# A change to a kernel

A Trainium2 kernel in Tile. Each change is traced through the code before it is run; then its result is given, and at the end why.

## The inputs

From the reference program:

~~~python
D_MODEL = 1024
BATCH = 1
SEQ = 2048
DEPTH = 1
HEAD_DIM = 64
MIX_WIDTH = D_MODEL
FOX_HEADS = (MIX_WIDTH // 2) // HEAD_DIM
SWA_Q_HEADS = (MIX_WIDTH // 2) // HEAD_DIM
SWA_KV_HEADS = 2
SWA_GROUP = SWA_Q_HEADS // SWA_KV_HEADS
WINDOW = 128
Q_BLOCK = 128
ROPE_THETA = 10000.0
RMS_EPS = 1e-6
FOX_W = FOX_HEADS * HEAD_DIM
SWA_W = SWA_Q_HEADS * HEAD_DIM
SWA_KV_W = SWA_KV_HEADS * HEAD_DIM
IN_SIZES = (FOX_W, FOX_W, FOX_W, FOX_HEADS, FOX_W, SWA_W, SWA_KV_W, SWA_KV_W, SWA_W)
IN_WIDTH = FOX_W * 4 + FOX_HEADS + SWA_W * 2 + SWA_KV_W * 2
kernel_name = "hybrid_fox_swa_sink_parallel_heads"
_drawn_inputs = setup_inputs
def setup_inputs(seed: int = 0) -> dict:
    key = jax.random.key(seed)
    ks = jax.random.split(key, 12)
    x = jax.random.normal(ks[0], (BATCH, SEQ, D_MODEL), jnp.float32)
    c = jax.random.normal(ks[1], (BATCH, D_MODEL), jnp.float32)
    positions = jnp.broadcast_to(jnp.arange(SEQ, dtype=jnp.int32)[None, :], (BATCH, SEQ))
    w_ada = jax.random.normal(ks[2], (DEPTH, D_MODEL, 3 * D_MODEL), jnp.float32) * (0.5 * D_MODEL ** -0.5)
    b_ada = jax.random.normal(ks[3], (DEPTH, 3 * D_MODEL), jnp.float32) * 0.02
    g_pre = 1.0 + 0.1 * jax.random.normal(ks[4], (DEPTH, D_MODEL), jnp.float32)
    w_in = jax.random.normal(ks[5], (DEPTH, D_MODEL, IN_WIDTH), jnp.float32) * D_MODEL ** -0.5
    b_fgate = jax.random.uniform(ks[6], (DEPTH, FOX_HEADS), jnp.float32, 1.0, 4.0)
    sinks = jax.random.normal(ks[7], (DEPTH, SWA_Q_HEADS), jnp.float32)
    w_out = jax.random.normal(ks[8], (DEPTH, MIX_WIDTH, D_MODEL), jnp.float32) * MIX_WIDTH ** -0.5
    g_post = 1.0 + 0.1 * jax.random.normal(ks[9], (DEPTH, D_MODEL), jnp.float32)
    return {"x": x, "c": c, "positions": positions, "w_ada": w_ada, "b_ada": b_ada,
            "g_pre": g_pre, "w_in": w_in, "b_fgate": b_fgate, "sinks": sinks,
            "w_out": w_out, "g_post": g_post}
def setup_inputs(seed=0):
    import zlib
    import numpy as np
    out = dict(_drawn_inputs(seed))
    spreads = {}
    factors = {'sinks': 8.0}
    for name, (base, spread) in spreads.items():
        noise = np.random.default_rng([zlib.crc32(name.encode()), seed]).standard_normal(out[name].shape)
        drawn = base * np.exp(spread * noise) if base else spread * noise
        out[name] = __import__('jax').numpy.asarray(drawn.astype(out[name].dtype))
    for name, factor in factors.items():
        out[name] = (out[name] * factor).astype(out[name].dtype)
    return out
~~~

## The kernel

This version passes the check below. Parts that the changes do not touch are left out, as marked.

~~~python
import math
from contextlib import ExitStack
import concourse.bass as bass
import concourse.tile as tile
from concourse import mybir
from concourse.bass_isa import ReduceOp
from concourse.masks import make_identity
from concourse._compat import with_exitstack
F32 = mybir.dt.float32
F16 = mybir.dt.float16
BF16 = mybir.dt.bfloat16
I16 = mybir.dt.int16
I32 = mybir.dt.int32
AF = mybir.ActivationFunctionType
ALU = mybir.AluOpType
AX = mybir.AxisListType
P = 128
S = 2048
D = 1024
KT = D // P
NB = S // P
CH = 512
NCH = S // CH
HALF = 1024
EPS = 1e-6
PS_SCALE = 2.0 ** -25
NEG = -1.0e30
LOWEST = -3.0e38
VB = P + 8
LIFT = 10.0 * math.log(2.0)
LIFT_A = 3.0 * math.log(2.0)
XA, XB, XC = 2.0 ** 15, 2.0 ** 6, 2.0 ** -5
XM, XR, VW = 66, 69, 129
LW = 72
TWO_PI = 2.0 * math.pi
OFF_QA, OFF_KA, OFF_VA, OFF_FA, OFF_ZA = 0, 512, 1024, 1536, 1544
OFF_QB, OFF_KB, OFF_VB, OFF_ZB = 2056, 2568, 2696, 2824
# ... lines 38 to 54 left out
):
    nc = tc.nc
    V, A, G, PE, SP = nc.vector, nc.scalar, nc.gpsimd, nc.tensor, nc.sync
    xs, os_ = x[0], out[0]
    w_ada0, w_in0, w_out0 = w_ada[0], w_in[0], w_out[0]
    DRAM = bass.MemoryType.DRAM
    PSUM = bass.MemoryType.PSUM
    dram = ctx.enter_context(tc.tile_pool(name="dram", bufs=1, space=DRAM))
    bkx = ExitStack()
    ps_bk = bkx.enter_context(tc.tile_pool(name="ps_bk", bufs=1, space=PSUM, reuse_waits="tile"))
    psx = ExitStack()
    ps_x = psx.enter_context(tc.tile_pool(name="ps_x", bufs=5, space=PSUM, reuse_waits="tile"))
    const = ctx.enter_context(tc.tile_pool(name="const", bufs=1))
    small = ctx.enter_context(tc.tile_pool(name="small", bufs=4))
    o_d = [dram.tile([CH, D], F32, name="o_d0")] + [dram.tile([4, 2, P, D], F16, name=f"o_d{t}") for t in range(1, NCH)]
    z_d = dram.tile([KT, P, S], F32, name="z_d")
    mx_d = [dram.tile([P, 1], F32, name=f"mx_d{n}") for n in range(3)]
    def sm(n, tag):
        return small.tile([P, n], F32, tag=tag, name=tag)
    def pow2_floor(dst, src, bits_tag):
        t = sm(1, bits_tag)
        V.tensor_scalar(t[:], src, 1.0e-30, None, op0=ALU.max)
        V.tensor_scalar(dst.bitcast(I32), t[:].bitcast(I32), 0x7F800000, None, op0=ALU.bitwise_and)
    def rsqrt_mean(dst, ss, n, eng=None):
        for _ in rsqrt_parts(dst, ss, n, eng=eng):
            pass
    def rsqrt_parts(dst, ss, n, more=None, eng=None):
        W = eng or V
        v = sm(n, "rs_v")
        if more is None:
            V.tensor_scalar(v[:], ss, -0.5 / D, -0.5 * EPS, op0=ALU.mult, op1=ALU.add)
        else:
            V.scalar_tensor_tensor(v[:], ss, -0.5 / D, more, op0=ALU.mult, op1=ALU.add)
        y = sm(n, "rs_y")
        h = small.tile([P, n], I32, tag="rs_h", name="rs_h")
        V.tensor_scalar(h[:], v[:].bitcast(I32), 1, 0x3FFFFFFF, op0=ALU.logical_shift_right, op1=ALU.bitwise_and)
        V.tensor_scalar(y[:].bitcast(I32), h[:], -1, 0x5F3759DF - (1 << 22), op0=ALU.mult, op1=ALU.add)
        for it in range(3):
            yield
            t = sm(n, "rs_t")
            if n == 1:
                W.scalar_tensor_tensor(t[:], y[:], y[:], v[:], op0=ALU.mult, op1=ALU.mult)
            else:
                W.tensor_tensor(t[:], y[:], y[:], op=ALU.mult)
                W.tensor_tensor(t[:], t[:], v[:], op=ALU.mult)
            y2 = dst if it == 2 else sm(n, "rs_y")
            if eng is None:
                V.scalar_tensor_tensor(y2[:], t[:], 1.5, y[:], op0=ALU.add, op1=ALU.mult)
            else:
                W.tensor_scalar(t[:], t[:], 1.5, None, op0=ALU.add)
                W.tensor_tensor(y2[:], t[:], y[:], op=ALU.mult)
            y = y2
    def root_scale(dst, ss):
        h = small.tile([P, 1], I32, tag="rs_h", name="sc_h")
        V.tensor_scalar(h[:], ss.bitcast(I32), 1, None, op0=ALU.logical_shift_right)
        V.tensor_scalar(dst.bitcast(I32), h[:], -1, 0x5F3759DF + (15 << 23), op0=ALU.mult, op1=ALU.add)
    right = ExitStack()
    hpx = ExitStack()
    hlate = ctx.enter_context(tc.tile_pool(name="hlate", bufs=1))
    hpool = hpx.enter_context(tc.tile_pool(name="hpool", bufs=1))
    wpool = right.enter_context(tc.tile_pool(name="wpool", bufs=2, side="right"))
    wpq = right.enter_context(tc.tile_pool(name="wpq", bufs=1, side="right"))
    mxp = right.enter_context(tc.tile_pool(name="mxp", bufs=3, side="right"))
    early = ExitStack()
    def early_pool(name, bufs):
        return early.enter_context(tc.tile_pool(name=name, bufs=bufs, side="right", reuse_waits="tile"))
    xin, hst, vbw = early_pool("xin", 4), early_pool("hst", 3), early_pool("vbw", 1)
    trig = early_pool("trig", 1)
    swx = ExitStack()
    swc = swx.enter_context(tc.tile_pool(name="swc", bufs=1))
    hT = [(hpool if i < 2 else hlate).tile([P, 2, KT, CH], F16, name=f"hT{i}") for i in range(NCH)]
    cosT = swc.tile([P, S], F32, name="cosT")
    sinT = swc.tile([P, S], F32, name="sinT")
    pH = const.tile([P, 1], F32, name="pH")
    Gp = const.tile([P, KT], F32, name="Gp")
    Shp = const.tile([P, KT], F32, name="Shp")
    ident = const.tile([P, P], F32, name="ident")
    identb = const.tile([P, P], BF16, name="identb")
    identh = const.tile([P, P], F16, name="identh")
    dmaskT = const.tile([P, P], BF16, name="dmaskT")
    lift = const.tile([P, 1], F32, name="lift")
    pfl = const.tile([P, 1], F32, name="pfl")
    csum = const.tile([P, 8, NB], F32, name="csum")
    dmask = const.tile([P, P], BF16, name="dmask")
    triu = const.tile([P, P], F32, name="triu")
    ones = const.tile([P, P], F32, name="ones")
    sil = const.tile([P, KT], F32, name="sil")
    kf = const.tile([P, 1], F32, name="kf")
    mxs = const.tile([P, 3], F32, name="mxs")
    bfg = const.tile([P, 8], F32, name="bfg")
    snk = const.tile([P, 8], F32, name="snk")
    fac8 = const.tile([P, KT], F32, name="fac8")
    wrt = const.tile([P, 1], F32, name="wrt")
    wsc = const.tile([P, KT], F32, name="wsc")
    ysc = const.tile([P, 1], F32, name="ysc")
    dgz = trig.tile([P, P], F32, name="dgz")
    def kappa(pw, name):
        kap = const.tile([P, 1], F32, name=f"kap_{name}")
        V.tensor_scalar(kap[:], pw[:], pH[:], 0.125, op0=ALU.mult, op1=ALU.mult)
        return kap
    bk = [ps_bk.tile([P, CH], F32, name=f"bk{n}") for n in range(3)]
    held, order_ = set(), [0, 1, 2]
    def bank(hold=False):
        n = next(n for n in order_ if n not in held)
        order_.remove(n)
        order_.append(n)
        if hold:
            held.add(n)
        return n
    def release(n):
        held.discard(n)
        order_.remove(n)
        order_.append(n)
    late = []
    def after(n, f):
        late.append([n, f])
    def tick():
        now = [f for n, f in late if n <= 1]
        late[:] = [[n - 1, f] for n, f in late if n > 1]
        for f in now:
            f()
# ... lines 176 to 178 left out
    def w_load(key, pieces, eng=None):
        raw = wpool.tile([P, KT, P], F32, tag="wraw", name=f"wr_{key}")
        o = 0
        for col0, n in pieces:
            (eng or G).dma_start(raw[:, :, o:o + n], w_in0[:, col0:col0 + n].rearrange("(k p) n -> p k n", p=P))
            o += n
        wq[key] = [raw]
    def w_load_kv():
        raw = vbw.tile([P, KT, P + VB], F32, tag="wraw", name="wr_kv")
        for o, col0, n in ((0, OFF_KB, 2 * P), (2 * P, OFF_FA, 8)):
            G.dma_start(raw[:, :, o:o + n], w_in0[:, col0:col0 + n].rearrange("(k p) n -> p k n", p=P))
        wq["kb"], wq["vb"] = [raw[:, :, 0:P]], [raw[:, :, P:]]
    def w_max(key):
        mx = sm(1, "w_mx")
        V.tensor_reduce(mx[:], wq[key][0][:], axis=AX.XY, op=ALU.max, apply_absolute_value=True)
        md = mx_d[len(kaps_seen) % 3]
        kaps_seen.append(key)
        G.dma_start(md[:], mx[:])
        wq[key].append(md)
    def w_back(key):
        mxr = mxp.tile([P, P], F32, tag="mxr", name="mxr")
        G.dma_start(mxr[:], wq[key].pop().rearrange("p o -> (p o)").partition_broadcast(P))
        wq[key].append(mxr)
# ... lines 202 to 217 left out
    def w_high(key):
# ... lines 219 to 221 left out
        if key[:2] == "va":
            j = int(key[2:])
            if j % 2 == 0:
                wv[j // 2] = fx["wv"].tile([P, 2, KT, 2 * P], F16, tag="whl", name=f"wh_va{j}")
            whl = wv[j // 2][:, :, :, (j % 2) * P:(j % 2 + 1) * P]
        else:
            whl = pool.tile([P, 2, KT, width], F16, tag="whl", name=f"wh_{key}")
        A.activation(whl[:, 0], raw[:], AF.Identity, scale=sw[:])
        wq[key].append(whl)
    def w_low(key, part, parts=2):
        raw, pw, sw, whl = wq[key]
        ks = slice(KT * part // parts, KT * (part + 1) // parts)
        V.scalar_tensor_tensor(whl[:, 1, ks], raw[:, ks], sw[:], whl[:, 0, ks], op0=ALU.mult, op1=ALU.subtract)
        if part == parts - 1:
            wq[key] = whl
            pws[key] = pw
    def w_split(key):
        w_scale(key)
        w_high(key)
        w_low(key, 0, 1)
    def o_store(on, pool, ci, rows_, cols_, eng, lag):
        if ci == 0:
            eng.dma_start(o_d[0][rows_, cols_].rearrange("(u p) c -> p u c", p=P), on)
            return
        u0, u1 = rows_.start // P, rows_.stop // P
        oh = pool.tile([P, u1 - u0, 2, on.shape[-1]], F16, tag="oh", name="oh")
        def low():
            V.tensor_tensor(oh[:, :, 1], on, oh[:, :, 0], op=ALU.subtract)
            eng.dma_start(o_d[ci][u0:u1, :, :, cols_].rearrange("u n p c -> p (u n) c"),
                          oh[:].rearrange("p u n c -> p (u n) c"))
        after(lag, lambda: A.activation(oh[:, :, 0], on, AF.Copy))
        after(lag + 1, low)
# ... lines 254 to 256 left out
    def col(name):
        return const.tile([P, 1], F32, name=name)
    def w_done(key):
# ... lines 260 to 267 left out
        elif kind == "qb":
# ... lines 269 to 273 left out
            snd[key] = const.tile([P, 2], F32, name=f"snd_{key}")
# ... lines 275 to 284 left out
    def pieces(key):
        kind, j = key[:2], int(key[2:] or 0)
        if kind == "qk":
            return [(OFF_QA + j * 64, 64), (OFF_KA + j * 64, 64)]
        return [({"qb": OFF_QB, "va": OFF_VA, "za": OFF_ZA, "zb": OFF_ZB}[kind] + j * P, P)]
    def proj_units(key, ci, evac):
        st_ = {}
        def unit(k):
            if k == 0:
                st_[0] = bank(True)
            whl, ps = wq[key], bk[st_[0]][:]
            for n, (a, b) in enumerate(((0, 0), (0, 1), (1, 0))):
                PE.matmul(ps, whl[:, a, k, :], hT[ci][:, b, k, :],
                          start=(k == 0 and n == 0), stop=(k == KT - 1 and n == 2))
            if k == KT - 1:
                evac(ps, lambda: release(st_[0]))
        return [lambda k=k: unit(k) for k in range(KT)]
# ... lines 302 to 317 left out
                def low():
                    for t in range(2):
                        V.scalar_tensor_tensor(lo[:, t], pv4[:, t], PS_SCALE, hi[:, t],
                                               op0=ALU.mult, op1=ALU.subtract)
                    release(st_[m])
                after(2, low)
        return [lambda n=n: unit(n) for n in range(16)]
    def evac_z(kt, key, ci):
        def evac(ps, free):
            t = op_.tile([P, CH], F32, tag="tz", name="tz")
            def mul():
                V.scalar_tensor_tensor(t[:], t[:], 1.0, ps, op0=ALU.add, op1=ALU.mult)
                free()
                G.dma_start(z_d[kt, :, ci * CH:(ci + 1) * CH], t[:])
            after(1, lambda: A.activation(t[:], ps, AF.Tanh, scale=czs[key][:]))
            after(2, mul)
        return evac
    xt, rstd, xlate = {}, {}, {}
    def load_x(t):
        if t // 4 == 1:
            xt[t] = hT[3][:, (t % 4) // 2, 4 * (t % 2):4 * (t % 2) + 4, :].rearrange("p k n -> p (k n)").bitcast(F32)
        else:
            xt[t] = (xlate["pool"] if t >= 12 else xin).tile([P, D], F32, tag="xt", name=f"xt{t}")[:]
        SP.dma_start(xt[t], xs[t * P:(t + 1) * P, :])
    def squares(ci, us=range(4), eng=None):
        if ci not in rstd:
            rstd[ci] = sm(4, "ss"), sm(4, "rst")
        for u in us:
            junk = hst.tile([P, D], BF16, tag="junk", name="junk", bufs=1)
            x_, sum_ = xt[ci * 4 + u], rstd[ci][0][:, u:u + 1]
            if eng is None:
                A.activation(junk[:], x_, AF.Square, accum_out=sum_)
            else:
                eng.scalar_tensor_tensor(junk[:], x_, 1.0, x_, op0=ALU.mult, op1=ALU.mult, accum_out=sum_)
    def root(ci):
        ss, rst = rstd[ci]
        rsqrt_mean(rst, ss[:], 4, G if ci else None)
    def normal(ci, us=range(4)):
        for u in us:
            t, r = ci * 4 + u, rstd[ci][1][:, u:u + 1]
            if ci == 0:
                A.activation(xt[t], xt[t], AF.Copy, scale=r)
            else:
                V.tensor_scalar(xt[t], xt[t], r, None, op0=ALU.mult)
    def turn(ci, k, px=None):
        px = px or ps_x.tile([P, CH], F32, tag="x", name="px")
        for u in range(4):
            PE.transpose(px[:, u * P:(u + 1) * P], xt[ci * 4 + u][:, k * P:(k + 1) * P], ident[:])
        hf = hst.tile([P, CH], F32, tag="hf", name="hf")
        hi, lo = hT[ci][:, 0, k, :], hT[ci][:, 1, k, :]
        def scaled():
            for dst in ([hi] if k % 2 == 0 else []) + [hf[:]]:
                A.activation(dst, px[:], AF.Identity, scale=Gp[:, k:k + 1], bias=Shp[:, k:k + 1])
        def split():
            if k % 2:
                V.tensor_copy(hi, hf[:])
            V.tensor_tensor(lo, hf[:], hi, op=ALU.subtract)
        return scaled, split
    def turn_x(ci, k):
        scaled, split = turn(ci, k)
        after(1, scaled)
        after(2, split)
    def spread(g):
        gr, gc = slice(32 * g, 32 * g + 32), slice(g * CH, (g + 1) * CH)
        for r in range(4):
            rr = slice(32 * r, 32 * r + 32)
            SP.dma_start(cosT[rr, gc], cs_[gr, :])
            SP.dma_start(sinT[rr, gc], (sp_ if r % 2 else sn_)[gr, :])
    start = ExitStack()
    st = start.enter_context(tc.tile_pool(name="start", bufs=1, reuse_waits="tile"))
    wad = start.enter_context(tc.tile_pool(name="wad", bufs=8, reuse_waits="tile"))
    with tc.manual_schedule():
        rows = st.tile([32, P], F32, name="rows")
        rowc = st.tile([KT + 1, P], F32, name="rowc")
        posi = st.tile([4, CH], I32, name="posi")
        posf = st.tile([4, CH], F32, name="posf")
        sel = st.tile([4, 4, 32], F32, name="sel")
        V.memset(ones[:], 1.0)
        V.memset(lift[:], LIFT_A)
        SP.dma_start(rowc[0:KT], c[0].rearrange("(k p) -> k p", p=P))
        SP.dma_start(rowc[KT:KT + 1], inv_freq.rearrange("p o -> o p"))
        SP.dma_start(posi[:], positions[0].rearrange("(g n) -> g n", g=4))
        wa = {}
        def load_ada(half, k):
            wa[half, k] = wad.tile([P, D], F32, tag="wa", name=f"wa{half}{k}")
            SP.dma_start(wa[half, k][:], w_ada0[k * P:(k + 1) * P, half * D:(half + 1) * D])
        A.dma_start(rows[0:8], g_pre[0].rearrange("(k p) -> k p", p=P))
        A.dma_start(rows[8:32], b_ada[0].rearrange("(k p) -> k p", p=P))
        for k in range(KT):
            load_ada(1, k)
        for t in range(2):
            load_x(t)
        make_identity(nc, ident)
        w_load_kv()
        G.dma_start(snk[:], sinks[0].partition_broadcast(P))
        G.dma_start(bfg[:], b_fgate[0].partition_broadcast(P))
        V.tensor_copy(identb[:], ident[:])
        V.tensor_copy(identh[:], ident[:])
        PE.transpose(bk[0][:, 0:KT + 1], rowc[:], ident[0:KT + 1, 0:KT + 1])
        colc = st.tile([P, KT + 1], F32, name="colc")
        cols = st.tile([P, 32], F32, name="cols")
        V.tensor_copy(sel[:], ident[0:4, 0:4].unsqueeze(2).broadcast_to([4, 4, 32]))
        V.tensor_copy(colc[:], bk[0][:, 0:KT + 1])
        th = st.tile([P, KT], F32, name="th")
        A.activation(th[:], colc[:, 0:8], AF.Tanh, scale=0.5)
        hc = st.tile([P, KT], F32, name="hc")
        V.tensor_scalar(hc[:], colc[:, 0:8], 0.5, None, op0=ALU.mult)
        V.tensor_copy(posf[:], posi[:])
        V.scalar_tensor_tensor(sil[:], th[:], 1.0, hc[:], op0=ALU.add, op1=ALU.mult)
        PE.matmul(bk[1][:], sel[:].rearrange("g a b -> g (a b)"), posf[:], start=True, stop=True)
        silb = st.tile([P, KT, P], F32, name="silb")
        V.tensor_copy(silb[:], sil[:].unsqueeze(2).broadcast_to([P, KT, P]))
        pm = {1: [ps_x.tile([P, CH], F32, tag="x", name="pm") for _ in range(2)], 0: [bk[1], bk[2]]}
        acc = [wpool.tile([P, D], F32, tag="wraw", name="acc0"), st.tile([P, D], F32, name="acc1")]
        def ada_mm(half, lhsT, rows_, begin, end):
            for n in range(2):
                PE.matmul(pm[half][n][:], lhsT, rows_[:, n * CH:(n + 1) * CH], start=begin, stop=end)
        def ada_pe(half, k, begin=False, end=False):
            ada_mm(half, silb[:, k, :], wa[half, k], begin, end)
        ada_pe(1, 0, True)
        PE.transpose(bk[2][:, 0:4 * KT], rows[:], ident[0:32, 0:32])
        def ada_dve(half, k, first_, parts=1):
            for n in range(parts):
                cc = slice(n * D // parts, (n + 1) * D // parts)
                if first_:
                    V.tensor_scalar(acc[half][:, cc], wa[half, k][:, cc], sil[:, k:k + 1], None, op0=ALU.mult)
                else:
                    V.scalar_tensor_tensor(acc[half][:, cc], wa[half, k][:, cc], sil[:, k:k + 1], acc[half][:, cc],
                                           op0=ALU.mult, op1=ALU.add)
        def ada_sum(half, end):
            ada_mm(half, ones[:], acc[half], False, end)
        def ada_col(half, dst):
            for k in range(KT):
                V.scalar_tensor_tensor(acc[half][:, k * P:(k + 1) * P], pm[half][k // 4][:, (k % 4) * P:(k % 4 + 1) * P],
                                       1.0, ident[:], op0=ALU.mult, op1=ALU.mult, accum_out=dst[:, k:k + 1])
        zero = st.tile([P, P], F32, name="zero")
        V.memset(zero[:], 0.0)
        dm32 = st.tile([P, P], F32, name="dm32")
        G.affine_select(dm32[:], zero[:], [[-1, P]], ALU.is_ge, NEG, base=0, channel_multiplier=1)
        dm32t = st.tile([P, P], F32, name="dm32t")
        G.affine_select(dm32t[:], zero[:], [[1, P]], ALU.is_ge, NEG, base=0, channel_multiplier=-1)
        G.affine_select(triu[:], ones[:], [[1, P]], ALU.is_ge, 0.0, base=0, channel_multiplier=-1)
        ang = st.tile([P, CH], F32, name="ang")
        kh = st.tile([P, CH], F32, name="kh")
        kl = st.tile([P, CH], F32, name="kl")
        V.tensor_scalar(ang[:], bk[1][:], colc[:, KT:KT + 1], None, op0=ALU.mult)
        MAGIC = 1.5 * 2.0 ** 23
# ... lines 465 to 470 left out
        for _ in range(3):
# ... lines 472 to 479 left out
        PI_IN = 3.1415925
        V.tensor_scalar(ang[:], ang[:], PI_IN, -PI_IN, op0=ALU.min, op1=ALU.max)
        sp_ = trig.tile([P, CH], F32, name="sp_")
        sn_ = trig.tile([P, CH], F32, name="sn_")
        cs_ = trig.tile([P, CH], F32, name="cs_")
# ... lines 485 to 492 left out
        def col8(name):
            return st.tile([P, KT], F32, name=name)
# ... lines 495 to 508 left out
        mx3 = st.tile([P, 2], F32, name="mx3")
# ... lines 510 to 516 left out
        m3 = st.tile([2, 1], F32, name="m3")
        V.tensor_reduce(m3[:], bk[0][0:2, 0:P], axis=AX.X, op=ALU.max)
        dg3 = st.tile([2, 2], F32, name="dg3")
# ... lines 520 to 556 left out
        bmx = st.tile([P, 1], F32, name="bmx")
        V.tensor_reduce(bmx[:], bnd[:], axis=AX.X, op=ALU.max)
        dgb = st.tile([P, P], F32, name="dgb")
# ... lines 560 to 562 left out
        bm = st.tile([P, 1], F32, name="bm")
        V.tensor_reduce(bm[:], bk[0][:, 0:P], axis=AX.X, op=ALU.max)
        pow2_floor(pH[:], bm[:], "p2t")
        ipH = st.tile([P, 1], F32, name="ipH")
# ... lines 567 to 588 left out
    def open_fox():
# ... lines 590 to 593 left out
        fxv = right.enter_context(tc.tile_pool(name="fxv", bufs=1, side="right", reuse_waits="tile"))
        vt = fx["vt"] = fxv.tile([P, NB, 8, VW], F16, name="vt")
        fx["wv"] = right.enter_context(tc.tile_pool(name="wv", bufs=1, side="right", reuse_waits="tile"))
        fx["lk"] = fxv.tile([P, LW], F16, name="lk")
        fx["lq"] = [fxv.tile([P, LW], F16, name=f"lq{n}") for n in range(2)]
        fx["cst"] = cst = fxv.tile([P, XR], F16, name="cst")
        fx["crow"] = fxv.tile([P, P], F16, name="crow")
# ... lines 601 to 604 left out
    def const_turn():
        px = bk[bank()][:]
        PE.matmul(px[0:XR, 0:P], fx["cst"][:], identh[:], start=True, stop=True)
        after(1, lambda: A.activation(fx["crow"][64:XR, :], px[64:XR, 0:P], AF.Copy))
    def va_units(p, ci):
        us = [lambda n=n: va_group(p, ci)[n]() for n in range(16)]
        return us[:8], us[8:]
    va_made = {}
    def va_group(p, ci):
        if (p, ci) not in va_made:
            va_made[p, ci] = value_units(p, ci, fx["vt"])
        return va_made[p, ci]
    swa = ExitStack()
    def swa_pool(name, bufs, **kw):
        return swa.enter_context(tc.tile_pool(name=name, bufs=bufs, reuse_waits="tile", **kw))
# ... lines 620 to 626 left out
    xlate["pool"] = xlx.enter_context(tc.tile_pool(name="xlate", bufs=4, reuse_waits="tile"))
    fl = fap.tile([P, NB, 8], F32, name="fl")
    kst = [kvp.tile([P, 2, S], F16, name=f"kst{g}") for g in range(2)]
    vb = kvp.tile([P, NB, 2, P], F16, name="vb")
    def evac_rope(ci, finish, pool):
        cols_ = slice(ci * CH, (ci + 1) * CH)
        def evac(ps, free):
            qf = swt.tile([P, CH], F32, tag="qf", name="qf")
            qs = swt.tile([P, CH], F32, tag="qs", name="qs")
            qc = op_.tile([P, CH], F32, tag="tz", name="qc")
            stg = (pool or abp).tile([P, 2, CH], F16, tag="st", name="stb")
            def copy():
                A.activation(qf[:], ps, AF.Copy, scale=PS_SCALE)
                for r in range(4):
                    SP.dma_start(qs[32 * r:32 * r + 32, :], qf[32 * (r ^ 1):32 * (r ^ 1) + 32, :])
            def cos():
                V.scalar_tensor_tensor(qc[:], ps, PS_SCALE, cosT[:, cols_], op0=ALU.mult, op1=ALU.mult)
                free()
            def low():
                V.tensor_tensor(stg[:, 1, :], qc[:], stg[:, 0, :], op=ALU.subtract)
                finish(stg)
            after(1, copy)
            after(2, cos)
            def sine():
                V.tensor_tensor(qs[:], qs[:], sinT[:, cols_], op=ALU.mult)
                V.tensor_tensor(qc[:], qc[:], qs[:], op=ALU.add)
# ... lines 653 to 656 left out
    def kb_units(ci):
        cols_ = slice(ci * CH, (ci + 1) * CH)
        def finish(stg):
            for g in range(2):
                for h in range(2):
                    SP.dma_start(kst[g][64 * h:64 * h + 64, :, cols_], stg[64 * g:64 * g + 64, :, :])
        return proj_units("kb", ci, evac_rope(ci, finish, stp))
# ... lines 664 to 678 left out
                def high():
                    for h in range(2):
                        A.activation(vb[:, t0:t0 + 2, h, 0:64], ps2[:, :, 64 * h:64 * h + 64], AF.Copy, scale=PS_SCALE)
                def low():
                    for h in range(2):
                        V.scalar_tensor_tensor(vb[:, t0:t0 + 2, h, 64:128], ps2[:, :, 64 * h:64 * h + 64], PS_SCALE,
                                               vb[:, t0:t0 + 2, h, 0:64], op0=ALU.mult, op1=ALU.subtract)
                    V.scalar_tensor_tensor(fl[:, t0:t0 + 2, :], ps2[:, :, P:VB], kf[:],
                                           bfg[:].unsqueeze(1).broadcast_to([P, 2, 8]), op0=ALU.mult, op1=ALU.add)
                    release(n)
# ... lines 689 to 691 left out
    def gates():
        nf = fap.tile([P, NB, 8], F32, name="nf")
        V.tensor_scalar(nf[:], fl[:], -1.0, None, op0=ALU.mult)
        na = fap.tile([P, NB, 8], F32, name="na")
        V.tensor_tensor(na[:], fl[:], nf[:], op=ALU.min)
        def logs():
            A.activation(na[:], na[:], AF.Exp)
            A.activation(na[:], na[:], AF.Ln, bias=1.0)
        def total():
            V.scalar_tensor_tensor(nf[:], nf[:], 0.0, na[:], op0=ALU.max, op1=ALU.add)
        def sums():
# ... lines 703 to 708 left out
            cm = fap.tile([P, 2, NB, 8], F32, name="cm")
# ... lines 710 to 718 left out
            tot = fap.tile([P, 4, 8], F32, name="tot")
# ... lines 720 to 731 left out
    def qb_units(j, ci):
        def finish(stg):
            ab[j, ci] = stg
        return proj_units(f"qb{j}", ci, evac_rope(ci, finish, None))
    class Pair:
        def __init__(self, j, i):
            self.j, self.i, self.g = j, i, j // 2
            self.blocks = [(i + e, max(i + e - 1, 0), 1 + min(i + e, 1)) for e in range(2)]
        def scores(self):
            self.pss = ps_s.tile([P, 2, CH], F32, tag="s", name="pss")
            q = ab[self.j, self.i // 4]
            for e, (i, k0, nk) in enumerate(self.blocks):
                qo, o = (i % 4) * P, e * 2 * P + (2 - nk) * P
                for n, (a, b) in enumerate(((0, 0), (0, 1), (1, 0))):
                    for h in range(2):
                        r = slice(64 * h, 64 * h + 64)
                        PE.matmul(self.pss[:, h, o:o + nk * P], q[r, a, qo:qo + P],
                                  kst[self.g][r, b, k0 * P:(i + 1) * P], start=(n == 0), stop=(n == 2))
# ... lines 750 to 762 left out
        def exps(self):
            key = f"qb{self.j}"
            self.rs = sm(4, "b_rs")
            self.sm_ = sws.tile([P, 4, P + 1], F32, tag="ss", name="sm_")
            for n in range(4):
                A.activation(self.sm_[:, n], self.s4[:, n // 2, n % 2], AF.Exp, scale=scl[key][:],
                             bias=self.nb[:, n:n + 1], accum_out=self.rs[:, n:n + 1])
        def turn(self):
            px = ps_t.tile([P, 4, P], F32, tag="t", name="pxb")
# ... lines 772 to 774 left out
            self.ptt = [ptp.tile([P, 2, 4, P], F16, tag=f"pt{b}", name="ptb") if even else
                        stp.tile([P, 2, CH], F16, tag="st", name="ptb") for b in range(2)]
            ptt = [t[:].rearrange("p a (n c) -> p a n c", n=4) if not even else t[:] for t in self.ptt]
            self.ptt = ptt
            fold = ptp.tile([P, 2, 4, P], F16, tag="fo", name="fold")
            def split():
                A.activation(fold[:, 0], px[:], AF.Copy)
                V.tensor_tensor(fold[:, 1], px[:], fold[:, 0], op=ALU.subtract)
                self.rinv = sm(4, "b_ri")
                V.reciprocal(self.rinv[:], self.rs[:])
                for n in range(2):
                    G.affine_select(ptt[0][:, n], fold[:, n], [[0, 4], [-1, P]], ALU.is_ge, 0.0,
                                    base=-1, channel_multiplier=1)
                    G.affine_select(ptt[1][:, n], fold[:, n], [[0, 4], [1, P]], ALU.is_ge, 0.0,
                                    base=0, channel_multiplier=-1)
            after(1, split)
        def pv(self):
            j, i = self.j, self.i
            po = ps_pv.tile([P, 4, 64], F32, tag="pv", name="pob")
# ... lines 794 to 800 left out
            def out_():
                on = onp.tile([P, 2, P], F32, tag="on", name="on")
                V.tensor_tensor(on[:].rearrange("p e (h d) -> p (e h) d", h=2), po[:],
                                self.rinv[:].unsqueeze(2).broadcast_to([P, 4, 64]), op=ALU.mult)
                o_store(on[:], onp, i // 4, slice((i % 4) * P, (i % 4 + 2) * P), slice((4 + j) * P, (5 + j) * P), G, 1)
# ... lines 806 to 843 left out
    def at_slice(n, f):
        events.setdefault(n, []).append(f)
    def z_all():
        PE.matmul(bk[2][:, 0:P], ones[:], dgz[:], start=True, stop=True)
        V.tensor_reduce(mxs[:, 2:3], bk[2][:, 0:P], axis=AX.X, op=ALU.max)
        wq["zb0"].append(mxs[:, 2:3])
# ... lines 850 to 881 left out
    N_PRO = len(punits)
# ... lines 883 to 892 left out
    N_SWA = len(punits)
# ... lines 894 to 896 left out
    def evac_qk(hd, ci):
        cols_ = slice(ci * CH, (ci + 1) * CH)
        def evac(ps, free):
            T = Ts[hd % 2]
            stg = stp.tile([P, 2, CH], F16, tag="st", name="stq")
            def lo():
                V.scalar_tensor_tensor(stg[:, 1, :], ps, PS_SCALE, stg[:, 0, :], op0=ALU.mult, op1=ALU.subtract)
                free()
                SP.dma_start(T[0:64, 0:2, cols_], stg[0:64, 0, :].unsqueeze(1).broadcast_to([64, 2, CH]))
                SP.dma_start(T[64:128, 3, cols_], stg[64:128, 0, :])
                SP.dma_start(T[0:64, 2:4, cols_], stg[64:128, :, :])
                SP.dma_start(T[64:128, 1, cols_], stg[0:64, 1, :])
            after(1, lambda: A.activation(stg[:, 0, :], ps, AF.Copy, scale=PS_SCALE))
            after(2, lo)
        return evac
    def qk_units(hd, ci):
        return proj_units(f"qk{hd}", ci, evac_qk(hd, ci))
    def za_units(hd, n):
        j, ci = hd // 2, 2 * (hd % 2) + n
        return proj_units(f"za{j}", ci, evac_z(j, f"za{j}", ci))
# ... lines 917 to 933 left out
    N_OPEN = len(punits)
    add("qk7", qk_units(7, 3))
    N_LAST = len(punits)
# ... lines 937 to 940 left out
    def fill(n, each=None):
        for _ in range(n):
            for f in events.pop(pos[0], []):
                f()
            punits[pos[0]]()
            pos[0] += 1
            if each:
                each()
    cnt = [0]
    def tick2():
        cnt[0] += 1
        if cnt[0] % 2 == 0:
            tick()
    swa_order = tc.manual_schedule()
    with swa_order:
# ... lines 956 to 966 left out
        NW = len(windows)
# ... lines 968 to 972 left out
        for n, wd in enumerate(windows):
# ... lines 974 to 998 left out
            wsq[n] = wsp.tile([P, 2 * P], F32, tag="wsq", name="wsq")
# ... lines 1000 to 1016 left out
    swx.close()
    fox = ExitStack()
    def fox_pool(name, bufs, **kw):
        return fox.enter_context(tc.tile_pool(name=name, bufs=bufs, reuse_waits="tile", **kw))
    ps_st = fox_pool("ps_st", 1, space=PSUM)
    ps_po = fox_pool("ps_po", 1, space=PSUM)
    ps_bx = fox_pool("ps_bx", 1, space=PSUM)
    bk += [ps_bx.tile([P, CH], F32, name=f"bk{n}") for n in (3, 4)]
    order_ += [3, 4]
    foxl, foxo = ExitStack(), ExitStack()
    op_ = foxl.enter_context(tc.tile_pool(name="opa", bufs=2, reuse_waits="tile"))
    stp = foxl.enter_context(tc.tile_pool(name="stpa", bufs=3, reuse_waits="tile"))
    fxq = fox_pool("fxq", 1, side="right")
    gat = fox_pool("gat", 1, side="right")
    fxr = fox_pool("fxr", 3, side="right")
    cmask = gat.tile([P, CH], BF16, name="cmask")
    fxs = ExitStack()
    fxp = fxs.enter_context(tc.tile_pool(name="fxp", bufs=3, side="right", reuse_waits="tile"))
    fxh = fxs.enter_context(tc.tile_pool(name="fxh", bufs=3, side="right", reuse_waits="tile"))
    gacc = gat.tile([P, D], F32, name="gacc")
    gw = {}
    def gate_load(k):
        gw[k] = gat.tile([P, D], F32, tag="gw", name=f"gw{k}")
        src = {KT: b_ada[0, 2 * D:3 * D].partition_broadcast(P), KT + 1: g_post[0].partition_broadcast(P)}
        G.dma_start(gw[k][:], src[k] if k in src else w_ada0[k * P:(k + 1) * P, 2 * D:3 * D])
    def gate_use(k):
        if k == 0:
            V.tensor_scalar(gacc[:], gw[k][:], sil[:, 0:1], None, op0=ALU.mult)
        elif k < KT:
            V.scalar_tensor_tensor(gacc[:], gw[k][:], sil[:, k:k + 1], gacc[:], op0=ALU.mult, op1=ALU.add)
        elif k == KT:
            for n in range(2):
                cc = slice(n * CH, (n + 1) * CH)
                pg = bk[bank()][:]
                PE.matmul(pg, ones[:], gacc[:, cc], start=True, stop=True)
                V.tensor_tensor(gw[k][:, cc], pg, gw[k][:, cc], op=ALU.add)
            V.tensor_copy(gacc[:], gw[k][:])
        else:
            V.tensor_tensor(gacc[:], gacc[:], gw[k][:], op=ALU.mult)
    def const_rows(n, eng):
        for slot, r0, r1 in ((0, 64, 66), (2, 66, 68), (0, 68, 69)):
            eng.dma_start(Ts[n][r0:r1, slot, :].rearrange("p (u q) -> p u q", q=P),
                          fx["crow"][r0:r1, :].unsqueeze(1).broadcast_to([r1 - r0, NB, P]))
    def ext_rows(cols, w, places):
        px = bk[bank()][:]
        PE.matmul(px[0:LW, 0:P], cols, identh[:], start=True, stop=True)
        rw = fxr.tile([48, P], F16, tag="rw", name="rw")
        def put():
            A.activation(rw[0:w, :], px[0:w, 0:P], AF.Copy)
            for c0, n, dst in places:
                SP.dma_start(dst, rw[c0:c0 + n, :])
        after(1, put)
    vt, lk, lq = fx["vt"], fx["lk"], fx["lq"]
    Ts = [fxq.tile([P, 4, S], F16, name=f"T{n}") for n in range(2)]
    def key_limbs(hd):
        cv = sm(NB, "a_cv")
        V.tensor_scalar(cv[:], csum[:, hd, :], isc[f"qk{hd}"][:], None, op0=ALU.mult)
        for col, x_, nx in ((0, XA, True), (1, XB, True), (2, XC, False)):
            lc = lk[:, NB * col:NB * col + NB]
            V.tensor_scalar(lc, cv[:], 1.0 / x_, None, op0=ALU.mult)
            if nx:
                cv2 = sm(NB, "a_cv")
                V.scalar_tensor_tensor(cv2[:], lc, -x_, cv[:], op0=ALU.mult, op1=ALU.add)
                cv = cv2
    def key_rows(hd):
        T = Ts[hd % 2]
        ext_rows(lk[:], 3 * NB,
                 [(0, 2 * NB, T[64:66, 2, :]), (2 * NB, NB, T[68:69, 2, :])])
    mxt = {}
    def max_units(hd, ci):
        T = Ts[hd % 2]
        def seg(u, pc):
            if (u, pc) == (0, 0):
                mxt[hd, ci] = sm(16, "a_m")
            m3 = mxt[hd, ci][:].rearrange("p (u c) -> p u c", u=4)
            i = 4 * ci + u
            w = CH if pc < ci else (u + 1) * P
# ... lines 1094 to 1114 left out
        def ext():
            ext_rows(lq[ci % 2][:], 8,
                     [(0, 8, T[66:68, 0, ci * CH:(ci + 1) * CH])])
# ... lines 1118 to 1120 left out
    class Step:
        def __init__(self, hd, ci, blocks, first, last):
            self.hd, self.ci, self.first, self.last = hd, ci, first, last
            self.blocks, o = [], 0
            for b in blocks:
                u0 = max(0, b - 4 * ci)
                self.blocks.append((b, u0, o))
                o += CH - u0 * P
            self.w = o
        def scores(self):
            T, ci = Ts[self.hd % 2], self.ci
            self.st = ps_st.tile([P, 2 * CH], F32, tag="st", name="sta")
            for b, u0, o in self.blocks:
                w = CH - u0 * P
                kb_ = slice(b * P, (b + 1) * P)
                qc = slice(ci * CH + u0 * P, (ci + 1) * CH)
                diag = b >= 4 * ci
                PE.matmul(self.st[:, o:o + w], T[:, 3, kb_], T[:, 1, qc], start=True, stop=False)
                PE.matmul(self.st[:, o:o + w], T[0:XR, 2, kb_], T[0:XR, 0, qc], start=False, stop=not diag)
                if diag:
                    PE.matmul(self.st[:, o:o + P], identb[:], dmaskT[:], start=False, stop=True)
        def exp32(self):
            self.p32 = fxp.tile([P, 2 * CH], F32, tag="p32", name="p32")
            A.activation(self.p32[:, :self.w], self.st[:, :self.w], AF.Exp, scale=scl[f"qk{self.hd}"][:], bias=lift[:])
        def high(self):
            self.ph = fxh.tile([P, 2, 2 * CH], F16, tag="ph", name="pha")
            A.activation(self.ph[:, 0, :self.w], self.p32[:, :self.w], AF.Copy)
        def low(self):
            V.tensor_tensor(self.ph[:, 1, :self.w], self.p32[:, :self.w], self.ph[:, 0, :self.w], op=ALU.subtract)
        def pv(self):
            hd, ph = self.hd, self.ph
            if self.first:
                self.po_[0] = ps_po.tile([P, 4, 65], F32, tag="po", name="poa")
# ... lines 1154 to 1162 left out
            if self.last:
                rinv = sm(4, "a_ri")
                V.reciprocal(rinv[:], po[:, :, 64])
                on = op_.tile([P, 4, 64], F32, tag="ona", name="ona")
# ... lines 1167 to 1174 left out
    NS = len(steps) // 8
# ... lines 1176 to 1182 left out
    M_HEAD, M_LEAD, PV_LAG = 44, 34, 2
    def w_slot(n):
        return oio["w"][:, n // KT, n % KT, :]
    def open_out():
# ... lines 1187 to 1189 left out
        wo = foxo.enter_context(tc.tile_pool(name="wo", bufs=1, reuse_waits="tile"))
        op_ = foxo.enter_context(tc.tile_pool(name="opo", bufs=2, reuse_waits="tile"))
        stp = Quarters(fx["wv"].tile([P, 2, KT, 2 * P], F16, tag="whl", name="sv"))
        oio["w"] = wo.tile([P, 2, KT, D], F16, name="wohl")
# ... lines 1194 to 1199 left out
    def w_out_load(m):
        k, cc = m % KT, slice((m // KT) * CH, (m // KT + 1) * CH)
        if m < KT:
            w_raw[m] = stp.tile([P, CH], F32, tag="st", name=f"wo{m}")
        else:
            w_raw[m] = hT[3][:, k // 4, 2 * (k % 4):2 * (k % 4) + 2, :].rearrange("p k n -> p (k n)").bitcast(F32)
        SP.dma_start(w_raw[m][:], w_out0[k * P:(k + 1) * P, cc])
    def xy(n):
        return hT[2][:, n // 2, 4 * (n % 2):4 * (n % 2) + 4, :].rearrange("p k n -> p (k n)").bitcast(F32)
    def w_out_split(m):
        k, cc = m % KT, slice((m // KT) * CH, (m // KT + 1) * CH)
        raw, hi = w_raw.pop(m), w_slot(k)[:, cc]
        A.activation(hi, raw[:], AF.Copy, scale=wsc[:, k:k + 1])
        V.scalar_tensor_tensor(w_slot(8 + k)[:, cc], raw[:], wsc[:, k:k + 1], hi, op0=ALU.mult, op1=ALU.subtract)
    oio = {}
    class Quarters:
        def __init__(self, whole):
            self.flat, self.n = whole[:].rearrange("p a k n -> p (a k n)"), 0
        def tile(self, shape, dtype, **kw):
            v = self.flat[:, self.n * HALF:(self.n + 1) * HALF]
            self.n = (self.n + 1) % 4
            if dtype == F32:
                return v.bitcast(F32)
            if dtype == BF16:
                v = v.bitcast(BF16)
            return v.rearrange("p (a b) -> p a b", a=shape[1])
    class Out:
        def __init__(self, t):
            self.t = t
# ... lines 1229 to 1246 left out
        def turn(self, lag):
# ... lines 1248 to 1251 left out
            self.hl = wpool.tile([P, 2, KT, P], F16, tag=("whl", "wraw")[self.t % 2], name="oz")
# ... lines 1253 to 1256 left out
            def gate():
                if self.t < 4:
                    for h in range(2):
                        z = self.z[:, 4 * h:4 * h + 4, :]
                        V.tensor_tensor(z, px[h], z, op=ALU.mult)
                    return
                of = ozp.tile([P, KT, P], F32, tag="of", name="of")
                V.tensor_tensor(of[:], self.oT[:, 0], self.oT[:, 1], op=ALU.add)
                V.tensor_tensor(self.z, of[:], self.z, op=ALU.mult)
            def squares_():
                junk = stp.tile([P, KT, P], BF16, tag="st", name="zj")
                A.activation(junk[:], self.z, AF.Square, accum_out=gs[:])
            def scale_():
                pg = bk[bank()][:, 0:1]
                PE.matmul(pg, ones[:].bitcast(BF16).rearrange("p (n two) -> p two n", two=2)[:, 1], gs1,
                          start=True, stop=True)
                root_scale(self.sc[:], pg)
                self.inv = sm(1, "w_sw")
                V.tensor_tensor(self.inv[:], self.sc[:], ysc[:], op=ALU.mult)
                V.reciprocal(self.inv[:], self.inv[:])
            after(1, gate)
            after(2, squares_)
            after(lag, scale_)
            after(lag + 1, lambda: A.activation(hi, self.z, AF.Copy, scale=self.sc[:]))
            after(lag + 2, lambda: V.scalar_tensor_tensor(lo, self.z, self.sc[:], hi, op0=ALU.mult, op1=ALU.subtract))
        def last(self, k):
            h, w = k // 4, CH // 2
            cc = slice(CH + h * w, CH + (h + 1) * w)
            if k == 0:
                self.x = xy(self.t % 2)
                SP.dma_start(self.x[:], xs[self.t * P:(self.t + 1) * P, :])
            if k % 4 == 0:
                self.b = bank(True)
            b = self.b
            py = bk[b][:, 0:w]
            for k2 in range(2 * (k % 4), 2 * (k % 4) + 2):
                for m_, (i, j) in enumerate(((0, 0), (0, 1), (1, 0))):
                    PE.matmul(py, self.hl[:, i, k2, :], w_slot(8 * j + k2)[:, cc],
                              start=(k2 == 0 and m_ == 0), stop=(k2 == KT - 1 and m_ == 2))
            if k % 4 < 3:
                return
            def evac():
                junk = stp.tile([P, 2, CH], BF16, tag="st", name="yj")
                A.activation(junk[:, 0, 0:w], py, AF.Square, scale=self.inv[:], accum_out=self.ss[:, 1 + h:2 + h])
                V.scalar_tensor_tensor(self.y[:, cc], py, self.inv[:], gacc[:, cc], op0=ALU.mult, op1=ALU.mult)
                release(b)
                if h == 0:
                    self.more = sm(4, "a_ri")[:, 0:1]
                    V.tensor_tensor(self.more, self.ss[:, 0:1], self.ss[:, 1:2], op=ALU.add)
                    V.tensor_scalar(self.more, self.more, -0.5 / D, -0.5 * EPS, op0=ALU.mult, op1=ALU.add)
                else:
                    self.rst = sm(1, "y_rs")
                    for _ in rsqrt_parts(self.rst, self.ss[:, 2:3], 1, self.more):
                        pass
                    self.store()
            after(1, evac)
        def product(self, n, k):
            if n == 1 and self.t == NB - 1:
                return self.last(k)
            cc = slice(n * CH, (n + 1) * CH)
            if k == 0:
                self.b = bank(True)
                if n == 0:
                    self.ss = sm(3, "y_ss")
                else:
                    self.x = xy(self.t % 2)
                    SP.dma_start(self.x[:], xs[self.t * P:(self.t + 1) * P, :])
            py, b = bk[self.b][:], self.b
            for m_, (i, j) in enumerate(((0, 0), (0, 1), (1, 0))):
                PE.matmul(py, self.hl[:, i, k, :], w_slot(8 * j + k)[:, cc],
                          start=(k == 0 and m_ == 0), stop=(k == KT - 1 and m_ == 2))
            if k < KT - 1:
                return
            def evac():
                if n == 0:
                    self.y = xy(2 + self.t % 2)
                junk = stp.tile([P, 2, CH], BF16, tag="st", name="yj")
                V.scalar_tensor_tensor(self.y[:, cc], py, self.inv[:], gacc[:, cc], op0=ALU.mult, op1=ALU.mult)
                A.activation(junk[:, 0, :], py, AF.Square, scale=self.inv[:], accum_out=self.ss[:, n:n + 1])
                release(b)
            after(1, evac)
            if n == 1:
                after(4, self.root)
                after(7, self.store)
        def root(self):
            ss = self.ss
            V.tensor_tensor(ss[:, 0:1], ss[:, 0:1], ss[:, 1:2], op=ALU.add)
            self.rst = sm(1, "y_rs")
            rsqrt_mean(self.rst, ss[:, 0:1], 1)
        def store(self):
            y, rst = self.y, self.rst
            parts = 2 if self.t == NB - 1 else 1
            for n in range(parts):
                cc = slice(n * D // parts, (n + 1) * D // parts)
                V.scalar_tensor_tensor(y[:, cc], y[:, cc], rst[:], self.x[:, cc], op0=ALU.mult, op1=ALU.add)
                SP.dma_start(os_[self.t * P:(self.t + 1) * P, cc], y[:, cc])
    outs = [Out(t) for t in range(NB)]
    ounits, oev, start_ = [], {}, {}
    for t, n in [(0, 0), (1, 0), (0, 1), (1, 1)] + [(t, n) for t in range(2, NB) for n in range(2)]:
        start_.setdefault(t, len(ounits))
        for q in range(KT):
            ounits.append(lambda t=t, n=n, q=q: outs[t].product(n, q))
            nxt = {(0, 1): 2, (2, 0): 3}.get((t, n))
            if q == 2 and nxt:
                ounits.append(lambda nxt=nxt: outs[nxt].turn(4))
    N_IN = 4 * KT + 1
    oev[0], oev[KT] = [outs[2].load], [outs[3].load]
    for t in range(4, NB):
        if t > 5:
            oev.setdefault(start_[t - 4] + 1, []).append(outs[t].load)
        oev.setdefault(start_[t] - 22, []).append(lambda t=t: outs[t].turn(5))
    opos = [0]
    def ofill(n, each=None):
        for _ in range(n):
            for f in oev.pop(opos[0], []):
                f()
            ounits[opos[0]]()
            opos[0] += 1
            if each:
                each()
    with tc.manual_schedule():
        mi = 0
        V.memset(cmask[:], 0.0)
        V.tensor_copy(cmask[:, 3 * P:], dmask[:])
        const_rows(0, SP)
        const_rows(1, A)
        key_limbs(0)
# ... lines 1384 to 1402 left out
        for _ in range(3):
# ... lines 1404 to 1485 left out
        ozp = ozx.enter_context(tc.tile_pool(name="ozp", bufs=2, side="right", reuse_waits="tile"))
        ofill(len(ounits) - opos[0], tick2)
        for _ in range(4):
# ... lines 1489 to 1494 left out
_INS = ["x", "c", "positions", "w_ada", "b_ada", "g_pre", "w_in", "b_fgate", "sinks", "w_out", "g_post"]
_OUTS = [((1, S, D), "float32")]
def kernel(**inputs):
# ... lines 1498 to 1504 left out
    for name in _INS:
        a = _np.ascontiguousarray(inputs[name])
        arrays[f"in_{name}_dram"] = a
        args.append(nc.dram_tensor(f"in_{name}_dram", a.shape, _mybir.dt.from_np(a.dtype), kind="ExternalInput").ap())
    freq = _np.array([[10000.0 ** (-(j % 32) / 32.0)] for j in range(P)], _np.float32)
    arrays["in_freq_dram"] = freq
    args.append(nc.dram_tensor("in_freq_dram", freq.shape, _mybir.dt.from_np(freq.dtype), kind="ExternalInput").ap())
    for i, (shape, dtype) in enumerate(_OUTS):
        dt = _mybir.dt.from_np(_np.dtype(dtype))
        args.append(nc.dram_tensor(f"out_{i}_dram", shape, dt, kind="ExternalOutput").ap())
# ... lines 1515 to 1519 left out
~~~

## The check

Each version is built for the chip and then run in the instruction-level simulator with its race detector on. The run must end, and the outputs must be finite and agree with the reference within bounds. A version can fail by a data race, a semaphore race, a deadlock, NaN or inf, wrong values, a read of memory that it has not written, or a refusal by the build. The simulator fills memory that was never written with NaN and refuses most reads of bytes that still belong to an earlier tile. Tile gives a tile its slot at its first write; tiles of one tag take their slots in the order in which the code first writes them, while other ready work may be reordered; a deadlock over slots is found when the kernel is built.

## Change 1, to the kernel above

~~~diff
--- before.py
+++ after.py
@@ -1052,7 +1052,7 @@
                 V.tensor_tensor(gw[k][:, cc], pg, gw[k][:, cc], op=ALU.add)
             V.tensor_copy(gacc[:], gw[k][:])
         else:
-            V.tensor_tensor(gacc[:], gacc[:], gw[k][:], op=ALU.mult)
+            V.scalar_tensor_tensor(gacc[:], gacc[:], 32.0, gw[k][:], op0=ALU.mult, op1=ALU.mult)
     def const_rows(n, eng):
         for slot, r0, r1 in ((0, 64, 66), (2, 66, 68), (0, 68, 69)):
             eng.dma_start(Ts[n][r0:r1, slot, :].rearrange("p (u q) -> p u q", q=P),
@@ -1302,12 +1302,10 @@
                 release(b)
                 if h == 0:
                     self.more = sm(4, "a_ri")[:, 0:1]
-                    V.tensor_tensor(self.more, self.ss[:, 0:1], self.ss[:, 1:2], op=ALU.add)
-                    V.tensor_scalar(self.more, self.more, -0.5 / D, -0.5 * EPS, op0=ALU.mult, op1=ALU.add)
+                    G.tensor_scalar(self.more, self.ss[:, 0:1], self.ss[:, 1:2], D * EPS, op0=ALU.add, op1=ALU.add)
                 else:
                     self.rst = sm(1, "y_rs")
-                    for _ in rsqrt_parts(self.rst, self.ss[:, 2:3], 1, self.more):
-                        pass
+                    G.tensor_scalar(self.rst[:], self.ss[:, 2:3], self.more, -0.5, op0=ALU.add, op1=ALU.pow)
                     self.store()
             after(1, evac)
         def product(self, n, k):
@@ -1340,9 +1338,10 @@
                 after(7, self.store)
         def root(self):
             ss = self.ss
-            V.tensor_tensor(ss[:, 0:1], ss[:, 0:1], ss[:, 1:2], op=ALU.add)
+            more = sm(4, "a_ri")[:, 0:1]
+            G.tensor_scalar(more, ss[:, 0:1], ss[:, 1:2], D * EPS, op0=ALU.add, op1=ALU.add)
             self.rst = sm(1, "y_rs")
-            rsqrt_mean(self.rst, ss[:, 0:1], 1)
+            G.tensor_scalar(self.rst[:], more, -0.5, None, op0=ALU.pow)
         def store(self):
             y, rst = self.y, self.rst
             parts = 2 if self.t == NB - 1 else 1
~~~

### Trace

1. The diff, in order.
   - `gate_use`, last branch: `gacc = gacc * gw[k]` becomes `gacc = (gacc * 32.0) * gw[k]`. It stays on VectorE, in place, F32 [128, 1024] in SBUF.
   - `Out.last`, `h == 0`: two V instructions on `self.more` (tag `a_ri`) become one `G.tensor_scalar` that adds `ss[:, 1:2]` and `D * EPS`.
   - `Out.last`, `h == 1`: the `rsqrt_parts` loop on V becomes one `G.tensor_scalar` with add, then `pow -0.5`, writing `self.rst` (tag `y_rs`).
   - `Out.root`: one V add and `rsqrt_mean` become a new `a_ri` tile and two G instructions, the second a `pow`. `ss[:, 0:1]` is no longer overwritten.
   - No PSUM bank, DMA or hand-written semaphore changes.

2. Arithmetic of the old normalisation. `rsqrt_parts` forms v = -0.5·ss/D - 0.5·EPS. Its step is y·(1.5 + v·y²), whose fixed point satisfies v·y² = -0.5, so y = (ss/D + EPS)^-0.5. With D = 1024 this equals (ss + D·EPS)^-0.5 · sqrt(1024), which is 32·(ss + 0.001024)^-0.5. The new `rst` is the same expression without the 32.

3. Does every use of the smaller `rst` receive the missing 32? `store` computes `y * rst + self.x`. The residual `self.x` is not multiplied by `rst`, so the factor must be in `y`. Before `store`, `y` is written in two places: `product`'s `evac` with `py * self.inv * gacc`, and `last`'s `evac` with the same expression over `cc`. Both multiply by `gacc`. Tile t = 15 takes columns 0..511 from `product(0, ·)` and 512..767 and 768..1023 from `last`. All carry 32 once, so the factor covers the whole output.

4. Does the 32 leak into the sum of squares? The square activations read `py` with `scale=self.inv[:]`, not `y` and not `gacc`. `ss` is therefore unchanged, and `D * EPS` is the right epsilon for it.

5. Is 32 applied once to `gacc`? `gate_use(k)` builds the sum for k = 0..7, adds the bias at k = 8, and only the `else` branch, k = KT + 1 = 9, multiplies by `g_post`. Repeating that branch would already have squared `g_post`, so one call must occur. The call lines are left out; the printed branch and the meaning of `g_post` are sufficient for the factor. The operand order `(in0, scalar, in1)` matches the neighbouring call for `0 < k < KT`. Both tensors are [128, 1024] F32 in SBUF.

6. The tail by hand, t = 15. `product(0, 7)` evacuates and writes `ss[:, 0:1]`. `last(3)` schedules the evac for h = 0: it writes `ss[:, 1:2]`, then `more = ss0 + ss1 + 0.001024`. `last(7)` schedules the evac for h = 1: it writes `ss[:, 2:3]`, then `rst = (ss2 + more)^-0.5`. All three column groups are counted and epsilon is counted once. Then `self.store()` reads `rst` in V for both halves.

7. An ordinary tile, t = 0, 7 or 14. `product` with n = 0 creates `ss` through `sm(3, "y_ss")` and writes column 0 at its evac. The n = 1 evac is queued with `after(1, ...)`, and `root` with `after(4, ...)`. Column 1 is thus traced before `more` is read. `root` then computes `more = ss0 + ss1 + 0.001024` and `rst = more^-0.5`. `store` runs at lag 7. Column 2 of `ss` is never written for these tiles; is it read? Only `last` reads `2:3`, so no unwritten byte enters `root`.

8. Cross-engine order. ScalarE writes `ss` by `accum_out`, GpSimd reads it and writes `rst`, and VectorE reads `rst` in `store`. All are pool tiles and the block is `tc.manual_schedule()`, which fixes order; Tile still tracks dependencies through the tile accesses. The G to G read of `more` is also tracked. Each of its reads falls in the same 16-partition share that wrote it, and the Trainium skill's stale-read warning for consecutive Pool instructions concerns partitions written by a different core.

9. Slots of `a_ri`. The tag has 4 slots of [128, 4] in `small`. The shape in `root` is `sm(4, "a_ri")`, the same as in the fox steps and in `last`, so no slot grows. Each `root` tile dies at the second G instruction. `self.more` of t = 15 lives from its h = 0 evac to its h = 1 evac. Between them at most the pending root of t = 14 takes another slot, so about two are live. The fox `rinv` tiles have earlier V readers. No later instruction is needed to free a slot that an earlier one awaits.

10. Slots of `y_rs` and `y_ss`. `y_rs` is allocated at the same points as before. `y_ss` is now released by G instead of V. Roots fall at lag 4 and stores at lag 7, while a half product is 8 units with `tick2`, so 4 ticks. Few of the four slots are live. The removed `rs_v`, `rs_y`, `rs_h` and `rs_t` requests take only internal scratch and their waits with them.

11. Can GpSimd block in a cycle? Its neighbours here include whatever DMAs are issued from G; `load` is partly left out. The new G instructions wait for ScalarE's squares, which wait for TensorE's bank. None of those, in traced order, depends on a G instruction traced after the wait. A delay is possible, a ring is not shown.

12. Operand legality. The three new G forms read and write only SBUF [128, 1] F32, so the rule against GpSimd touching PSUM is met; `py` itself is still read by V and A. `G.tensor_scalar` with an immediate already builds, through `rsqrt_parts` with `eng=G`. A pointer scalar with an immediate second scalar is used on V by `kappa`. The pointer form on G and `ALU.pow` on any engine do not occur in printed code, and the Trainium skill does not say whether GpSimd takes `pow`. This remains open.

13. Values under `pow`. The base is a sum of squares plus 0.001024, so strictly positive. No NaN from a negative base and no infinity from zero can arise. The old method used three Newton steps; a direct power is at least comparable if evaluated in fp32. `y` is F32 in the `hT[2]` view, so 32 times larger values cannot overflow.

14. Weighing. The algebra closes in every path, slots and ordering hold, and no unwritten column is read. The riskiest new access is the G read of `ss` after ScalarE's `accum_out`, closed by Tile's tracking of the `y_ss` tile. The one remaining exposure is a build refusal of `pow` or the pointer scalar on GpSimd, for which no printed line gives evidence. The forecast is a pass.

Verdict before the run: it passes the check (chance of passing: 82 in 100).

### Result

The version was refused by the build.

~~~text
AssertionError: tensor_scalar on nc.gpsimd: op0=pow and op1=bypass must each be one of bypass, add, subtract, mult, max, min, is_equal, is_gt, is_ge, is_le, is_lt, the Pool engine's TENSOR_SCALAR op set (neuron-cc: NCC_IXCG966 "Instruction engine check failed (Pool)"; a bit-vector op pair is a Vector-engine-only form there, NCC_IBIR766). not_equal and the bit-vector ops run on nc.vector.tensor_scalar; divide, pow, mod and abs_max on neither engine's tensor_scalar
  line 1515, in kernel: hybrid_layer(tc, *args)
  line 1436, in hybrid_layer: tick()
  line 175, in tick: f()
  line 1344, in root: G.tensor_scalar(self.rst[:], more, -0.5, None, op0=ALU.pow)
~~~

## Trying a fix

Step 12 left open whether GpSimd takes `pow`; the message settles it. The refused line is the change's second instruction in `root`, `op0=ALU.pow`: pow is outside the Pool engine's `tensor_scalar` op set, and neither engine's `tensor_scalar` takes it, so moving it to V is no cure. The pointer-scalar sum just before it was accepted when traced. `last` makes the same slip with `op1=ALU.pow`. The repair must supply (ss + D·EPS)^-0.5 without pow in `tensor_scalar`, and without the 32 now held in `gacc`. `rsqrt_parts` can: its Newton steps need v = -0.5·(ss + D·EPS), which an add and a mult form on G. Its `-0.5 / D` would count 32 twice, so its `more` branch must change.

~~~diff
--- before.py
+++ after.py
@@ -85,5 +85,5 @@
             V.tensor_scalar(v[:], ss, -0.5 / D, -0.5 * EPS, op0=ALU.mult, op1=ALU.add)
         else:
-            V.scalar_tensor_tensor(v[:], ss, -0.5 / D, more, op0=ALU.mult, op1=ALU.add)
+            W.tensor_scalar(v[:], ss, more, -0.5, op0=ALU.add, op1=ALU.mult)
         y = sm(n, "rs_y")
         h = small.tile([P, n], I32, tag="rs_h", name="rs_h")
@@ -93,5 +93,5 @@
             yield
             t = sm(n, "rs_t")
-            if n == 1:
+            if n == 1 and eng is None:
                 W.scalar_tensor_tensor(t[:], y[:], y[:], v[:], op0=ALU.mult, op1=ALU.mult)
             else:
@@ -1306,5 +1306,6 @@
                 else:
                     self.rst = sm(1, "y_rs")
-                    G.tensor_scalar(self.rst[:], self.ss[:, 2:3], self.more, -0.5, op0=ALU.add, op1=ALU.pow)
+                    for _ in rsqrt_parts(self.rst, self.ss[:, 2:3], 1, self.more, G):
+                        pass
                     self.store()
             after(1, evac)
@@ -1342,5 +1343,6 @@
             G.tensor_scalar(more, ss[:, 0:1], ss[:, 1:2], D * EPS, op0=ALU.add, op1=ALU.add)
             self.rst = sm(1, "y_rs")
-            G.tensor_scalar(self.rst[:], more, -0.5, None, op0=ALU.pow)
+            for _ in rsqrt_parts(self.rst, more, 1, 0.0, G):
+                pass
         def store(self):
             y, rst = self.y, self.rst
~~~

No pow remains. Both callers form v on G with add and mult, seed on V through the existing bit operations, and run three Newton steps on G in forms that `root(ci)` already uses for n = 4. The fixed point lacks the 32 that `gacc` carries. The `rs_` tags return with unchanged tile sizes and counts per call, now crossing between G and V under tracked dependencies. A later refusal of the pointer scalar on G is the main remaining risk. Chance of passing: 88 in 100.

The patched version passed the check.

The run confirms that the refusal is gone and that the outputs agree; the patched version was not run on a chip. The patch cures the fault: the program no longer asks for the refused operation, and the pointer-scalar forms on GpSimd built. The 32 in `gacc` and the sums on GpSimd stay. It gives up the direct power, so the scratch tiles and Newton steps return. No hunk was run alone.

## Why change 1 failed

The deciding rule comes from the message: an ALU operation is legal only if the instruction form on that engine admits it. Before the change these lines kept to it: the root came from bit operations on V and a multiply-add iteration, and where `rsqrt_parts` ran with `eng=G`, its only `tensor_scalar` on GpSimd was an add.

On a chip. The build refuses this version, so no program exists and nothing reaches a chip.

The trace in hindsight. Step 12 met the fault and let it go. It wrote that "`ALU.pow` on any engine do not occur in printed code" and that this "remains open", and step 14 then forecast a pass, naming the build refusal as the one remaining exposure. A missing precedent was weighed too lightly, although `pow` was the only new ALU operation in the change. The printed code could have raised the suspicion: the kernel took a bit-trick with three refinement trips over a direct power. The op list itself is known from the message.

Step 9 is slightly off as well. It lets the root of t = 14 fall between the two evacs of t = 15. At one tick per two units that root comes after 4 ticks, the `h == 0` evac only after about 7, so it has already run. The slot conclusion is unaffected. The algebra of steps 2 to 6 also stands in the patched version, but the scratch tiles that step 10 counts as removed are back there.

To carry over. When a change moves arithmetic to another engine or brings in a new ALU operation, check that exact operation against the set allowed for that instruction on that engine. A legal `add` in `G.tensor_scalar` says nothing about `pow` there.
